# A change to a kernel

A Trainium2 kernel in raw Bass. Each change is traced through the code before it is run; then its result is given, and at the end why.

## The inputs

From the reference program:

~~~python
D_MODEL = 1024
BATCH = 1
SEQ = 256
DEPTH = 1
HEAD_DIM = 64
N_HEADS_MOBA = 8
N_HEADS_SB = 8
MOBA_WIDTH = N_HEADS_MOBA * HEAD_DIM
SB_WIDTH = N_HEADS_SB * HEAD_DIM
N_BRANCHES = 2
IN_WIDTH = 3 * MOBA_WIDTH + 3 * SB_WIDTH + N_BRANCHES * D_MODEL
MOBA_BLOCK = 256
MOBA_TOPK = 3
MOBA_Q_CHUNK = 16
SB_Q_BLOCK = 128
D_FF = 2816
CONV_WIDTH = 3
REL_BUCKETS = 32
REL_MAX_DIST = 128
NORM_EPS = 1e-6
NEG_INF = -1e30
DEPTH_2 = 2
GRID_W = 64
CTX_LEN = 256
EPS = 1e-6
A_WIDTH = D_MODEL // 2
A_CONV_W = 31
B_GROUPS = 4
B_WIDTH = D_MODEL // 2
B_GROUP_DIM = B_WIDTH // B_GROUPS
C_WIDTH = D_MODEL // 2
C_CONV_W = 3
N_Q_HEADS = (D_MODEL // 2) // HEAD_DIM
N_KV_HEADS = max(N_Q_HEADS // 4, 1)
Q_GROUP = N_Q_HEADS // N_KV_HEADS
ATT_WIDTH = N_Q_HEADS * HEAD_DIM
KV_WIDTH = N_KV_HEADS * HEAD_DIM
WINDOW = 128
BLOCK = 128
ROPE_BASE = 10000.0
NEG_INF_2 = -1e30
EVEN_IN = 3 * A_WIDTH + 2 * B_WIDTH
EVEN_MIX = A_WIDTH + B_WIDTH
ODD_MIX = C_WIDTH + ATT_WIDTH
def setup_inputs(seed=0):
    out = dict(first_inputs(seed))
    for name, value in second_inputs(seed + 1).items():
        if name != "x":
            out[name + "_2"] = value
    return out
def setup_inputs(seed=0):
    import zlib
    import numpy as np
    out = dict(_drawn_inputs(seed))
    spreads = {}
    factors = {'b_conv': 4.628,
     'ctx_2': 16.248,
     'c_ctx_2': 7.575,
     'e_norm_2': 8.0,
     'e_b_mod_2': 5.238,
     'e_a_conv_b_2': 8.0,
     'e_a_ln_g_2': 8.0,
     'e_a_ln_b_2': 8.0,
     'e_a_pw_b_2': 8.0,
     'o_norm_2': 7.673,
     'o_b_mod_2': 3.637,
     'o_sink_2': 8.0,
     'final_norm_2': 8.43}
    for name, (base, spread) in spreads.items():
        noise = np.random.default_rng([zlib.crc32(name.encode()), seed]).standard_normal(out[name].shape)
        drawn = base * np.exp(spread * noise) if base else spread * noise
        out[name] = __import__('jax').numpy.asarray(drawn.astype(out[name].dtype))
    for name, factor in factors.items():
        out[name] = (out[name] * factor).astype(out[name].dtype)
    return out
~~~

## The kernel

This version passes the check below. Parts that the changes do not touch are left out, as marked.

~~~python
import numpy as np
from contextlib import ExitStack
import concourse.bass as bass
from concourse import mybir
F32 = mybir.dt.float32
F32R = mybir.dt.float32r
BF16 = mybir.dt.bfloat16
ALU = mybir.AluOpType
ACT = mybir.ActivationFunctionType
AX_X = mybir.AxisListType.X
P = 128
T = 256
D = 1024
KT = D // P
HD = 64
NH = 8
FF_STEPS = 11
CHUNK = 2048
RAW = 4
SPL = 3
EPS = 1e-6
NEG = -1e30
BIG = 3.0e38
QK = 0.125
LIN_QKV, LIN_GATE, LIN_BR, LIN_OUT, LIN_FFN = 0, 12, 20, 24, 28
LIN_EIN = LIN_FFN + 3 * FF_STEPS
LIN_PW = LIN_EIN + 10
LIN_EOUT = LIN_PW + 1
LIN_OIN = LIN_EOUT + 4
LIN_OOUT = LIN_OIN + 13
N_LIN = LIN_OOUT + 4
OIN_PARTS = {u: [(u, 0), (u, 1)] if u < 4 else [(4 + (u - 4) // 2, u % 2)] for u in range(16)}
OIN_CHUNK = {u: parts[-1][0] for u, parts in OIN_PARTS.items() if parts[-1][1] == 1}
MOD_FIRST = 8
N_MOD = 48
LIN_OPEN = 1
ADA_SC_M, ADA_SH_M, ADA_GT_M, ADA_SH_F, ADA_SC_F, ADA_GT_F = 0, 4, 8, 12, 16, 20
E_SC, E_SH, E_GT, O_SC, O_SH, O_GT = 24, 28, 32, 36, 40, 44
CONV_W = 31
CONV_VECTOR = {2: [(0, 0, 13)], 3: [(0, 13, 25)], 4: [(0, 25, 31), (2, 0, 4)], 5: [(2, 4, 16)], 6: [(2, 16, 28)],
               7: [(2, 28, 31), (3, 0, 14)], 8: [(3, 14, 31)]}
CONV_SCALAR = {2: [(1, 0, 7)], 3: [(1, 7, 14)], 4: [(1, 14, 21)], 5: [(1, 21, 28)], 6: [(1, 28, 31), (3, 0, 6)],
               7: [(3, 6, 17)], 8: [(3, 17, 28)], 9: [(3, 28, 31)]}
PRODS = 3
def stream_order():
    order = [("lin", 0)] + [("mod", m) for m in range(MOD_FIRST)]
    m = MOD_FIRST
    for j in range(LIN_BR + 3):
        order += [("lin", j)] if j else []
        n = int(j % 3 == 2) if j < LIN_GATE else 0 if j == LIN_GATE else 2 if j < LIN_BR - 1 else 1
        order += [("mod", m + k) for k in range(n)]
        m += n
    order += [("lin", j) for j in range(LIN_BR + 3, LIN_FFN + 1)]
    order += [("mod", m), ("lin", LIN_FFN + 1)]
    m += 1
    for i in range(FF_STEPS - 1):
        j = LIN_FFN + 2 + 3 * i
        order += [("lin", j), ("lin", j + 1), ("mod", m), ("lin", j + 2)]
        m += 1
    order += [("lin", LIN_EIN - 1)]
    for j in range(LIN_EIN, N_LIN):
        n = int(LIN_EIN + 2 <= j < LIN_EIN + 4 or LIN_EOUT < j < LIN_EOUT + 4 or LIN_OIN + 4 <= j < LIN_OIN + 8)
        order += [("mod", m + k) for k in range(n)]
        m += n
        order += [("lin", j)]
    assert m == N_MOD
    return order
ORDER = stream_order()
RAW_OF_LIN = [0] * N_LIN
RAW_OF_MOD = [0] * N_MOD
for _r, (_kind, _n) in enumerate(ORDER):
    (RAW_OF_LIN if _kind == "lin" else RAW_OF_MOD)[_n] = _r
VEC_SIZES = [("mod_bias", 4 * N_MOD), ("g_mix", 8), ("g_ffn", 8), ("g_final", 8),
# ... lines 74 to 76 left out
VEC = {}
# ... lines 78 to 81 left out
N_VEC = _at
# ... lines 83 to 87 left out
def mod_col(m, t, v):
    return 4 * m + 2 * t + v
def build(nc, xs_d, cond_d, vec_d, rel_d, w_d, fw_d, c0_d, c1_d, c2_d, c3_d, diff_d, out_d):
    ctx = ExitStack()
    with ctx:
        def sb(name, shape, dt=F32):
            return ctx.enter_context(nc.sbuf_tensor(name, shape, dt))
        sems = {}
        def sem(name):
            if name not in sems:
                sems[name] = ctx.enter_context(nc.semaphore(name))
            return sems[name]
# ... lines 100 to 116 left out
        arena = sb("arena", [P, 10496])
        att = sb("att", [P, 7 * 384])
        rstd = sb("rstd", [P, 2 * T])
        bank = [ctx.enter_context(nc.psum_tensor(f"bank{i}", [P, 512], F32)) for i in range(4)]
        wide = ctx.enter_context(nc.psum_tensor("wide", [P, 4, 512], F32))
# ... lines 122 to 129 left out
        TREV = 3
# ... lines 131 to 145 left out
        UW = T + 30
        u_pad = arena[:, 0:4 * 2 * UW].rearrange("p (t s n) -> p t s n", t=4, s=2)
        b_val = arena[:, 2304:4352].rearrange("p (t n) -> p t n", n=512)
        sgate = arena[:, 4352:8448].rearrange("p (t n) -> p t n", n=512)
        conv = arena[:, 8448:10496].rearrange("p (t n) -> p t n", n=512)
        ln_tmp = arena[:, 0:2048].rearrange("p (t n) -> p t n", n=512)
        glu = arena[:, 4352:5376].rearrange("p (t n) -> p t n", n=512)
        y_b = b_val
        four = [att[:, 0:512], att[:, 512:1024]]
        conv_prod = [att[:, 1024 + 512 * n:1536 + 512 * n] for n in range(PRODS)]
        q_raw = arena[:, 0:1024]
        q_rot = arena[:, 1024:2048].rearrange("p (t n) -> p t n", n=T)
        k_all = arena[:, 2048:2560]
        k_raw = arena[:, 2560:2816]
        v_tok = arena[:, 3072:3584].rearrange("p (t n) -> p t n", n=P)
        rot_tmp = arena[:, 3584:4608]
        ccx = arena[:, 4608:4608 + 4 * 258].rearrange("p (t n) -> p t n", n=258)
        cb = arena[:, 5696:6720].rearrange("p (t n) -> p t n", n=T)
        cg_ag = arena[:, 6720:8768].rearrange("p (t n) -> p t n", n=T)
        y_c = arena[:, 0:1024].rearrange("p (t n) -> p t n", n=T)
        c3 = arena[:, 9472:9472 + N_C3]
        rope_cos, rope_sin, swap, band = c3[:, 0:256], c3[:, 256:512], c3[:, 512:640], c3[:, 640:896]
        w_prob = [att[:, 0:512], att[:, 512:1024]]
        w_pt = [att[:, 1024:1536], att[:, 1536:2048]]
        def col(name, i):
            return vec[:, bass.ds(VEC[name] + i, 1)]
        def modc(m, t, v=0):
            return modv[:, mod_col(m, t, v):mod_col(m, t, v) + 1]
        def shift_col(base, k, v=0):
            return modc(base + k // 2, k % 2, v)
        def conv_part(t, k, engine):
            acc, src = conv[:, t, :].rearrange("p (s n) -> p s n", s=2), u_pad[:, t, :, k:k + T]
            if t == 3:
                s = 0 if engine == "vector" else 1
                acc, src = acc[:, s, :], src[:, s, :]
            return acc, src
        def mod_row(base, v):
            return modv[:, 4 * base:4 * base + 16].rearrange("p (k v) -> p k v", v=2)[:, :, v]
        class Steps:
            def __init__(self, eng, name):
                self.eng, self.sem, self.base, self.off = eng, sem(name), 0, 0
            def mark(self, ins):
                self.base += 1
                ins.then_inc(self.sem, 1)
            def value(self):
                return self.off + self.base
            def wait(self):
                self.eng.wait_ge(self.sem, self.value())
            def enter(self, i, per):
                self.off, self.per, self.start = i * per, per, self.base
            def leave(self, count):
                assert self.base - self.start == self.per, (self.base, self.start, self.per)
                self.base = self.start + self.per * count
                self.off = 0
        NORMS = {"mix": (0, 0, 0, (ADA_SH_M, 0), 0), "even_ctx": (1, 1, 24, (E_SH, 1), 24),
# ... lines 201 to 203 left out
        def square_tmp(name):
            return gain_sq if name == "odd_ctx" else norm_tmp
        def squares_before(n):
            return KT * (n + (n > 3))
        block = ctx.enter_context(nc.Block())
        @block.sync
        def _(sp):
            def load(r, slot, freed=None):
                if freed is not None:
                    sp.wait_ge(sem("lo_done" if freed[0] == "lin" else "mod_done"), freed[1] + 1)
                src = w_d[bass.ds(r, 1), :, :].rearrange("a p n -> (a p) n")
                sp.dma_start(raw[:, slot, :], src).then_inc(sem(f"arrived{slot}"), 16)
            for r in range(MOD_FIRST + 4):
                load(r, r % RAW, ORDER[r - RAW] if r >= RAW else None)
# ... lines 218 to 236 left out
        def _(pool):
            pool.memset(zeros[:, :], 0.0).then_inc(sem("zeros_set"), 1)
            for h in range(NH):
                pool.wait_ge(sem("sb_ln"), h + 1)
                pool.wait_ge(sem("sb_relu"), h + 1)
                nc.gpsimd.tensor_tensor(sb_r, sb_r, sb_t, ALU.add).then_inc(sem("sb_sum"), 1)
                pool.wait_ge(sem("sb_sum"), h + 1)
                nc.gpsimd.tensor_tensor(sb_r, sb_r, past, ALU.mult).then_inc(sem("sb_kept"), 1)
            def product(c):
                pool.wait_ge(sem("gelu_done"), c + 1)
                pool.wait_ge(sem("value_conv"), c + 1)
                nc.gpsimd.tensor_tensor(cv, cv, cg, ALU.mult).then_inc(sem("ffn_mult"), 1)
                pool.wait_ge(sem("g_hi_done"), c + 1)
                nc.gpsimd.tensor_tensor(g_lo[:, :, :], cv, g_hi[:, :, :].bitcast(F32), ALU.subtract).then_inc(sem("g_lo_done"), 1)
            product(0)
            with pool.Fori(0, FF_STEPS - 1) as i:
                product(i + 1)
            pool.wait_ge(sem("ffn_down_evac"), 8)
            pool.memset(u_pad[:, :, :, 0:15], 0.0).then_inc(sem("pads_set"), 1)
            pool.memset(u_pad[:, :, :, 15 + T:UW], 0.0).then_inc(sem("pads_set"), 1)
            n = 0
            for t in (1, 3):
                pool.wait_ge(sem("conv_opened"), 1 if t == 1 else 2)
                for k in range(1, CONV_W):
                    acc, _ = conv_part(t, k, "scalar")
                    pool.wait_ge(sem("prod_ready"), n + 1)
                    if n:
                        pool.wait_ge(sem("prod_used"), n)
                    prod = conv_prod[n % PRODS]
                    prod = prod.rearrange("p (s n) -> p s n", s=2) if t == 1 else prod[:, 0:T]
                    nc.gpsimd.tensor_tensor(acc, acc, prod, ALU.add).then_inc(sem("prod_used"), 1)
                    n += 1
            for g in range(4):
                pool.wait_ge(sem("y_b_raw"), g + 1)
                pool.wait_ge(sem("ein_evac"), 10)
                nc.gpsimd.tensor_tensor(y_b[:, g, :], y_b[:, g, :], sgate[:, 4 + g, :], ALU.mult).then_inc(sem("y_b"), 1)
        @block.scalar
        def _(act):
            me = Steps(act, "act_steps")
            act.dma_start(cond_ada, bass.AP(cond_d.tensor, 0, [[0, P], [1, D]])).then_inc(sem("cond_ada_loaded"), 16)
            act.dma_start(rel[0:32, :], rel_d).then_inc(sem("rel_loaded"), 16)
# ... lines 278 to 281 left out
            def split(j, slot=None, rslot=None, arrived=None):
                if isinstance(j, int):
                    if j >= N_LIN:
                        return
                    r = RAW_OF_LIN[j]
                    slot, rslot, arrived = j % SPL, r % RAW, 16 * (r // RAW + 1)
                act.wait_ge(sem(f"arrived{rslot}"), arrived)
                if not isinstance(j, int) or j >= SPL:
                    act.wait_ge(sem("lin_done"), LIN_OPEN + j - (SPL - 1))
                nc.scalar.copy(w_hi[:, slot, :], raw[:, rslot, :]).then_inc(sem("hi_done"), 1)
            preloads = []
            def preload(func):
                preloads.append(func)
                c = 39 + len(preloads)
                me.mark(nc.scalar.activation(small[:, c:c + 1], eps_col, func))
            def squares(name, ready):
                n, s = NORMS[name][:2]
                preload(ACT.Ln)
                for k in range(KT):
                    for sname, v in ready(k):
                        act.wait_ge(sem(sname), v)
                    nc.scalar.activation(square_tmp(name)[:, k, :], xs[:, k, s * T:(s + 1) * T],
                                         ACT.Square).then_inc(sem("squares"), 1)
            def rstd_of(name):
                n, s = NORMS[name][:2]
                act.wait_ge(sem("sumsq"), n + 1)
                out = rstd[:, s * T:(s + 1) * T]
                me.mark(nc.scalar.activation(out, bank[2 + s][:, s * T:(s + 1) * T], ACT.Ln, bias=EPS_AP, scale=1.0 / D))
                me.wait()
                nc.scalar.activation(out, out, ACT.Exp, scale=-0.5).then_inc(sem("rstd_ready"), 1)
            def shift_hi(name):
                n, s, _, (sh, v), before = NORMS[name]
                for k in range(KT):
                    act.wait_ge(sem("normed"), before + k + 1)
                    nc.scalar.activation(h_hi[:, k, s * T:(s + 1) * T], norm_tmp[:, k, :], ACT.Identity,
                                         bias=shift_col(sh, k, v), scale=1.0).then_inc(sem("norm_hi"), 1)
            eps_col = small[:, 63:64]
            eps2_col = small[:, 59:60]
            EPS_AP = eps_col
# ... lines 321 to 328 left out
            def load_trev(h):
                act.dma_start(trev[:, h % TREV, :], bass.AP(diff_d.tensor, 384 * h, [[1, P], [1, T]])
                              ).then_inc(sem(f"trev_loaded{h % TREV}"), 16)
# ... lines 332 to 344 left out
                    act.wait_ge(sem("lin_done"), LIN_OPEN + j + 1)
# ... lines 346 to 350 left out
            for h in range(NH + 1):
# ... lines 352 to 380 left out
                if h:
                    act.wait_ge(sem("sb_min"), h)
                    if h >= 2:
                        act.wait_ge(sem("pv_done"), h - 1)
                    nc.scalar.activation(aw, sb_e, ACT.Exp, scale=QK).then_inc(sem("aw_ready"), 1)
                if h < NH:
                    me.wait()
                    nc.scalar.activation(sb_t, sb_t, ACT.Ln, bias=1.0).then_inc(sem("sb_ln"), 1)
                    if h:
                        act.wait_ge(sem("e_done"), h)
                    nc.scalar.activation(sb_r, wide[:, 2, 0:384], ACT.Relu, scale=QK).then_inc(sem("sb_relu"), 1)
                    split(j + 2)
                if h < NH:
                    act.wait_ge(sem("lin_done"), LIN_OPEN + j + 1)
# ... lines 395 to 422 left out
            def conv_first(which, dst, c):
                for t in range(2):
                    tile = 2 * c + t + (22 if which else 0)
                    nc.scalar.activation(dst[:, t, :], bank[which][:, t * T:(t + 1) * T], ACT.Identity,
                                         bias=col("b_conv", tile), scale=col("w_conv", 88 + tile)).then_inc(sem("tap2"), 1)
            split(LIN_FFN + 2)
            act.wait_ge(sem("lin_done"), LIN_OPEN + LIN_FFN + 1)
            conv_first(0, cv, 0)
            split(LIN_FFN + 3)
            act.wait_ge(sem("lin_done"), LIN_OPEN + LIN_FFN + 2)
# ... lines 433 to 441 left out
                act.wait_ge(sem("lin_done"), LIN_OPEN + j + 1)
# ... lines 443 to 445 left out
                act.wait_ge(sem("lin_done"), LIN_OPEN + j + 2)
# ... lines 447 to 451 left out
                act.wait_ge(sem("lin_done"), LIN_OPEN + j + 3)
# ... lines 453 to 455 left out
            for k in range(KT):
                act.wait_ge(sem("ffn_down_evac"), k + 1)
                nc.scalar.activation(norm_tmp[:, k, :], xs[:, k, 0:T], ACT.Square).then_inc(sem("squares"), 1)
                nc.scalar.activation(gain_sq[:, k, :], xs[:, k, 0:T], ACT.Square,
                                     scale=col("g_final", k)).then_inc(sem("squares"), 1)
            act.wait_ge(sem("sumsq"), 4)
            nc.scalar.activation(rstd[:, 0:T], bank[2][:, 0:T], ACT.Ln, bias=EPS_AP,
                                 scale=1.0 / D).then_inc(sem("sumsq_read"), 1)
            act.wait_ge(sem("both_sums"), 1)
            me.mark(nc.scalar.activation(rstd2, rstd2, ACT.Ln, bias=eps2_col, scale=1.0 / D))
            me.wait()
            me.mark(nc.scalar.activation(rstd2, rstd2, ACT.Exp, scale=-0.5))
            nc.scalar.activation(rstd[:, 0:T], rstd[:, 0:T], ACT.Exp, scale=-0.5).then_inc(sem("rstd_ready"), 1)
            shift_hi("even_x")
            shift_hi("even_ctx")
# ... lines 471 to 473 left out
            def chunk_banks(i):
                b = 2 * (i % 2)
                return wide[:, b:b + 2, :]
            def fourier_evac(g):
                for s in range(2):
                    act.wait_ge(sem("four_a"), 2 * g + s + 1)
                    if g:
                        act.wait_ge(sem("four_b"), g)
                    nc.scalar.copy(four[s], bank[2 * s][:, :]).then_inc(sem("four_ready"), 1)
            def fourier_out(g):
                act.wait_ge(sem("four_b"), g + 1)
                nc.scalar.copy(y_b[:, g, :], bank[1][:, :]).then_inc(sem("y_b_raw"), 1)
            n_prod = 0
            for i in range(10):
                split(LIN_EIN + i + 2)
                for t, k0, k1 in CONV_SCALAR.get(i, ()):
                    act.wait_ge(sem("glu_done"), 1 if t == 1 else 2)
                    act.wait_ge(sem("pads_set"), 2)
                    for k in range(k0, k1):
                        acc, src = conv_part(t, k, "scalar")
                        if k == 0:
                            nc.scalar.activation(acc, src, ACT.Identity, bias=col("a_conv_b", t),
                                                 scale=col("a_conv_w", t)).then_inc(sem("conv_opened"), 1)
                            continue
                        if n_prod >= PRODS:
                            act.wait_ge(sem("prod_used"), n_prod - PRODS + 1)
                        prod = conv_prod[n_prod % PRODS]
                        prod = prod.rearrange("p (s n) -> p s n", s=2) if t == 1 else prod[:, 0:T]
                        nc.scalar.activation(prod, src, ACT.Copy,
                                             scale=col("a_conv_w", 4 * k + t)).then_inc(sem("prod_ready"), 1)
                        n_prod += 1
                act.wait_ge(sem("lin_done"), LIN_OPEN + LIN_EIN + i + 1)
                src = chunk_banks(i)
                if i < 4 and i % 2 == 0:
                    ins = nc.scalar.copy(u_pad[:, i:i + 2, :, 15:15 + T], src.rearrange("p t (s n) -> p t s n", s=2))
                elif i < 4:
                    if i == 3:
                        act.wait_ge(sem("glu_done"), 1)
                    ins = nc.scalar.activation(glu, src, ACT.Sigmoid)
                elif i < 6:
                    ins = nc.scalar.copy(b_val[:, 2 * (i - 4):2 * (i - 4) + 2, :], src)
                else:
                    t = 2 * (i - 6)
                    ins = nc.scalar.activation(sgate[:, t:t + 2, :], src, ACT.Silu)
                ins.then_inc(sem("ein_evac"), 1)
                if i >= 7:
                    fourier_out(i - 7)
                if i >= 6:
                    fourier_evac(i - 6)
            fourier_out(3)
            preload(ACT.Ln)
            for t in range(4):
                act.wait_ge(sem("centered"), t + 1)
                nc.scalar.activation(ln_tmp[:, t, :], conv[:, t, :], ACT.Square).then_inc(sem("ln_squares"), 1)
            act.wait_ge(sem("ln_sumsq"), 1)
            me.mark(nc.scalar.activation(rstd[:, :], bank[3][:, :], ACT.Ln, bias=EPS_AP, scale=1.0 / 512))
            me.wait()
            nc.scalar.activation(rstd[:, :], rstd[:, :], ACT.Exp, scale=-0.5).then_inc(sem("ln_rstd"), 1)
            preload(ACT.Silu)
            silu_at = []
            for t in range(5):
# ... lines 535 to 539 left out
                if t:
                    act.wait_ge(me.sem, silu_at[t - 1])
                    nc.scalar.copy(h_hi[:, t - 1, :], conv[:, t - 1, :]).then_inc(sem("u_hi"), 1)
            split(LIN_PW + 2)
            for t in range(4):
                act.wait_ge(sem("y_a"), t + 1)
                nc.scalar.copy(h_hi[:, 4 + t, :], ln_tmp[:, t, :]).then_inc(sem("y_hi"), 1)
            act.wait_ge(sem("lin_done"), LIN_OPEN + LIN_PW + 1)
# ... lines 548 to 563 left out
                act.wait_ge(sem("lin_done"), LIN_OPEN + j + 1)
# ... lines 565 to 570 left out
            def window_pt(u):
                act.wait_ge(sem("wt_done"), u + 1)
                if u >= 2:
                    act.wait_ge(sem("wpv_done"), u - 1)
                nc.scalar.copy(w_pt[u % 2], bank[2 + u % 2][:, :]).then_inc(sem("wpt_ready"), 1)
            for u in range(18):
# ... lines 577 to 579 left out
                if u < 16:
# ... lines 581 to 587 left out
                    nc.scalar.activation(small[:, 33 + 2 * (u % 2):34 + 2 * (u % 2)], nb, ACT.Exp, scale=1.0,
                                         bias=col("sink", t + 4 * b)).then_inc(sem("wexp"), 1)
                if c is not None:
                    act.wait_ge(sem("lin_done"), LIN_OPEN + LIN_OIN + 3 + c + 1)
                    src = wide[:, c % 2, :].rearrange("p (t n) -> p t n", n=T)
                    if c < 4 and c % 2 == 0:
                        nc.scalar.copy(ccx[:, c:c + 2, 1:1 + T], src).then_inc(sem("oin_evac"), 1)
                    elif c in (4, 5):
                        nc.scalar.copy(cb[:, 2 * c - 8:2 * c - 6, :], src).then_inc(sem("oin_evac"), 1)
                    elif c >= 6:
                        nc.scalar.copy(cg_ag[:, 2 * (c - 6):2 * (c - 6) + 2, :], src).then_inc(sem("oin_evac"), 1)
                if 1 <= u < 17:
                    window_pt(u - 1)
# ... lines 601 to 613 left out
        def _(dve):
# ... lines 615 to 623 left out
                    dve.wait_ge(sem("lin_done"), LIN_OPEN + j - (SPL - 1))
# ... lines 625 to 635 left out
            def mods_before(j):
                r, mods = RAW_OF_LIN[j] - 1, []
                while r > MOD_FIRST and ORDER[r][0] == "mod":
                    mods.insert(0, ORDER[r][1])
                    r -= 1
                return mods
            def mod_static(m, j):
                r = RAW_OF_MOD[m]
                mod(m, r % RAW, 16 * (r // RAW + 1), j, j % SPL)
            def split(j, slot=None, rslot=None, mod_before=None, done=0):
                if isinstance(j, int):
                    if j >= N_LIN:
                        return
                    slot, rslot = j % SPL, RAW_OF_LIN[j] % RAW
                if isinstance(j, int):
                    for mod_before in mods_before(j)[done:]:
                        mod_static(mod_before, j)
                    mod_before = (mods_before(j) or [None])[-1]
                if mod_before is not None:
                    dve.wait_ge(sem("mod_done"), mod_before + 1)
                dve.wait_ge(sem("hi_done"), j + 1)
                nc.vector.tensor_tensor(w_lo[:, slot, :], raw[:, rslot, :], w_hi[:, slot, :].bitcast(F32),
                                        ALU.subtract).then_inc(sem("lo_done"), 1)
            def coefficients(at, gain, scale_cols):
                nc.vector.scalar_tensor_tensor(coef[:, at:at + 8], scale_cols, 1.0, vec[:, VEC[gain]:VEC[gain] + 8],
                                               ALU.add, ALU.mult).then_inc(sem("coef_ready"), 1)
            batches = []
            def mod_bias(m0, m1):
                one = m0 < E_SC or m0 >= O_GT
                dve.wait_ge(sem("mod_done"), m1)
                a, b = 4 * m0, 4 * m1
                dst, bias = modv[:, a:b], vec[:, VEC["mod_bias"] + a:VEC["mod_bias"] + b]
                if one:
                    dst, bias = (z.rearrange("p (c v) -> p c v", v=2)[:, :, 0] for z in (dst, bias))
                nc.vector.tensor_tensor(dst, dst, bias, ALU.add).then_inc(sem("mod_biased"), 1)
                batches.append(m1)
                dve.wait_ge(sem("mod_biased"), len(batches))
            def norm(name, coefs_before, rstd_of=None):
                n, s, at, (sh, v), before = NORMS[name]
                if rstd_of is None:
                    rstd_of = rstd[:, s * T:(s + 1) * T]
                dve.wait_ge(sem("rstd_ready"), n + 1)
                dve.wait_ge(sem("coef_ready"), coefs_before)
                for k in range(KT + 2):
                    if k < KT:
                        nc.vector.scalar_tensor_tensor(norm_tmp[:, k, :], xs[:, k, s * T:(s + 1) * T],
                                                       coef[:, at + k:at + k + 1], rstd_of,
                                                       ALU.mult, ALU.mult).then_inc(sem("normed"), 1)
                    if k >= 2:
                        dve.wait_ge(sem("norm_hi"), before + k - 1)
                        nc.vector.scalar_tensor_tensor(h_lo[:, k - 2, s * T:(s + 1) * T], norm_tmp[:, k - 2, :],
                                                       shift_col(sh, k - 2, v),
                                                       h_hi[:, k - 2, s * T:(s + 1) * T].bitcast(F32),
                                                       ALU.add, ALU.subtract).then_inc(sem("norm_lo"), 1)
            nc.vector.memset(rel[32:33, :], 1.0).then_inc(sem("rel_one"), 1)
            nc.vector.memset(small[:, 59:60], EPS * EPS).then_inc(sem("eps_set"), 1)
# ... lines 692 to 747 left out
            for i in range(4):
                split(LIN_BR + i + 2)
                n, two = i // 2, i % 2
                dve.wait_ge(sem("lin_done"), LIN_OPEN + LIN_BR + i + 1)
# ... lines 752 to 756 left out
                if not two:
                    nc.vector.tensor_tensor(m, src, g, ALU.mult).then_inc(sem("br_evac"), 1)
                else:
                    if n:
                        dve.wait_ge(sem("mixed"), n)
                    nc.vector.tensor_tensor(mix2, src, g, ALU.mult).then_inc(sem("br_evac"), 1)
                    dve.wait_ge(sem("br_evac"), i + 1)
                    nc.vector.tensor_tensor(m, m, mix2, ALU.add).then_inc(sem("mixed"), 1)
                    dve.wait_ge(sem("mixed_hi"), n + 1)
                    nc.vector.tensor_tensor(h_lo[:, 4 * n:4 * n + 4, 0:T], m.rearrange("p (k n) -> p k n", n=T),
                                            h_hi[:, 4 * n:4 * n + 4, 0:T].bitcast(F32),
                                            ALU.subtract).then_inc(sem("mixed_lo"), 1)
            for i in range(4):
                split(LIN_OUT + i + 2)
                dve.wait_ge(sem("lin_done"), LIN_OPEN + LIN_OUT + i + 1)
                for t in range(2):
                    k = 2 * i + t
                    nc.vector.scalar_tensor_tensor(xs[:, k, 0:T], bank[i % 2][:, t * T:(t + 1) * T], shift_col(ADA_GT_M, k),
                                                   xs[:, k, 0:T], ALU.mult, ALU.add).then_inc(sem("out_evac"), 1)
            norm("ffn", 2)
            def conv_taps(which, dst, c):
# ... lines 778 to 783 left out
                for t in range(2):
# ... lines 785 to 787 left out
                    if t == 0:
                        me.mark(ins)
                ins.then_inc(sem("gate_conv" if which else "value_conv"), 1)
            split(LIN_FFN + 2)
            conv_taps(0, cv, 0)
# ... lines 793 to 813 left out
            for k in range(KT):
# ... lines 815 to 818 left out
                        dve.wait_ge(sem("lin_done"), LIN_OPEN + LIN_EIN)
                nc.vector.scalar_tensor_tensor(xs[:, k, 0:T], wide[:, k // 2, (k % 2) * T:(k % 2 + 1) * T],
                                               shift_col(ADA_GT_F, k), xs[:, k, 0:T], ALU.mult,
                                               ALU.add).then_inc(sem("ffn_down_evac"), 1)
            dve.wait_ge(sem("sumsq"), 4)
            me.mark(nc.vector.tensor_copy(rstd2, bank[3][:, 0:T]))
            me.wait()
            dve.wait_ge(sem("sumsq_read"), 1)
            nc.vector.scalar_tensor_tensor(rstd2, bank[2][:, 0:T], EPS, rstd2, ALU.mult, ALU.add).then_inc(sem("both_sums"), 1)
            norm("even_x", 5, rstd_of=rstd2)
            norm("even_ctx", 5)
            taps = 0
            for i in range(10):
                split(LIN_EIN + i + 2)
                if i == 0:
                    for k in range(KT):
                        nc.vector.scalar_tensor_tensor(xs[:, k, 0:T], xs[:, k, 0:T], col("g_final", k), rstd[:, 0:T],
                                                       ALU.mult, ALU.mult).then_inc(sem("final_scaled"), 1)
                if i in (2, 4):
                    dve.wait_ge(sem("ein_evac"), i)
                    dst = u_pad[:, i - 2:i, :, 15:15 + T]
                    nc.vector.tensor_tensor(dst, dst, glu.rearrange("p t (s n) -> p t s n", s=2),
                                            ALU.mult).then_inc(sem("glu_done"), 1)
                for t, k0, k1 in CONV_VECTOR.get(i, ()):
                    dve.wait_ge(sem("glu_done"), 1 if t == 0 else 2)
                    dve.wait_ge(sem("pads_set"), 2)
                    for k in range(k0, k1):
                        acc, src = conv_part(t, k, "vector")
                        if k == 0:
                            ins = nc.vector.tensor_scalar(acc, src, col("a_conv_w", t), col("a_conv_b", t), ALU.mult, ALU.add)
                        else:
                            dve.wait_ge(sem("conv_tap"), taps)
                            ins = nc.vector.scalar_tensor_tensor(acc, src, col("a_conv_w", 4 * k + t), acc, ALU.mult, ALU.add)
                        ins.then_inc(sem("conv_tap"), 1)
                        taps += 1
            dve.wait_ge(sem("ln_sum"), 1)
            for t in range(4):
                nc.vector.scalar_tensor_tensor(conv[:, t, :], bank[2][:, :], -1.0 / 512, conv[:, t, :],
                                               ALU.mult, ALU.add).then_inc(sem("centered"), 1)
            dve.wait_ge(sem("ln_rstd"), 1)
            for t in range(6):
                if t < 4:
                    nc.vector.tensor_tensor(conv[:, t, :], conv[:, t, :], rstd[:, :], ALU.mult).then_inc(sem("ln_scaled"), 1)
                if t >= 2:
                    dve.wait_ge(sem("u_hi"), t - 1)
                    nc.vector.tensor_tensor(h_lo[:, t - 2, :], conv[:, t - 2, :], h_hi[:, t - 2, :].bitcast(F32),
                                            ALU.subtract).then_inc(sem("u_lo"), 1)
            for t in range(4):
# ... lines 867 to 869 left out
                    dve.wait_ge(sem("lin_done"), LIN_OPEN + LIN_PW + 1)
                nc.vector.scalar_tensor_tensor(ln_tmp[:, t, :], wide[:, t, :], col("pw_b", t), sgate[:, t, :],
                                               ALU.add, ALU.mult).then_inc(sem("y_a"), 1)
                dve.wait_ge(sem("y_hi"), t + 1)
                nc.vector.tensor_tensor(h_lo[:, 4 + t, :], ln_tmp[:, t, :], h_hi[:, 4 + t, :].bitcast(F32),
# ... lines 875 to 880 left out
            for i in range(4):
                split(LIN_EOUT + i + 2)
                dve.wait_ge(sem("lin_done"), LIN_OPEN + LIN_EOUT + i + 1)
                for t in range(2):
                    for s in range(2):
# ... lines 886 to 889 left out
                        nc.vector.scalar_tensor_tensor(xs[:, k, c], wide[:, 2 * (i % 2) + t, c], shift_col(E_GT, k, s),
                                                       xs[:, k, c], ALU.mult, ALU.add).then_inc(sem("eout_evac"), 1)
            mod_bias(36, 44)
            coefficients(32, "o_norm", mod_row(O_SC, 0))
# ... lines 894 to 909 left out
            me.wait()
            nc.vector.tensor_tensor(q_rot.rearrange("p t n -> p (t n)"), q_raw, rot_tmp, ALU.add).then_inc(sem("roped"), 1)
            me.mark(nc.vector.tensor_tensor(k_raw, k_raw, rope_cos, ALU.mult))
            dve.wait_ge(sem("roped"), 1)
            me.mark(nc.vector.tensor_tensor(rot_tmp[:, 0:T], bank[2][:, 0:T], rope_sin, ALU.mult))
            me.wait()
            nc.vector.tensor_tensor(k_all[:, 0:T], k_raw, rot_tmp[:, 0:T], ALU.add).then_inc(sem("roped"), 1)
            for u in range(16):
                c = OIN_CHUNK.get(u)
# ... lines 919 to 927 left out
                    dve.wait_ge(sem("lin_done"), LIN_OPEN + LIN_OIN + 3 + c + 1)
# ... lines 929 to 965 left out
            for i in range(4):
                split(LIN_OOUT + i + 2)
                dve.wait_ge(sem("lin_done"), LIN_OPEN + LIN_OOUT + i + 1)
                for t in range(2):
                    k = 2 * i + t
                    nc.vector.scalar_tensor_tensor(xs[:, k, 0:T], bank[i % 2][:, t * T:(t + 1) * T], shift_col(O_GT, k),
                                                   xs[:, k, 0:T], ALU.mult, ALU.add).then_inc(sem("oout_evac"), 1)
            dve.wait_ge(sem("rstd_ready"), 7)
            for k in range(KT):
# ... lines 975 to 977 left out
        def _(pe):
            mm = nc.tensor.matmul
            ident, ones = c0[:, 0:P], c0[:, P:2 * P]
            def triple(out, w, x, start, stop, skip=False):
                for n, (a, b) in enumerate(((0, 0), (0, 1), (1, 0))):
                    last = mm(out, w[a], x[b], start=start and n == 0, stop=stop and n == 2, skip_group_check=skip)
                return last
            def whl(slot, a, n):
                return w_hi[:, slot, a:a + n], w_lo[:, slot, a:a + n]
            def hhl(k, a, n):
                return h_hi[:, k, a:a + n], h_lo[:, k, a:a + n]
            def features(j, slot, outs, a, n, order=None, ready=None):
                pe.wait_ge(sem("lo_done"), j + 1)
                order = order or [(k, k) for k in range(KT)]
                for m in range(2):
                    for i, (k, hk) in enumerate(order):
                        if ready and m == 0:
                            ready(hk)
                        last = triple(outs[m], whl(slot, 256 * k + P * m, P), hhl(hk, a, n), i == 0, i == KT - 1)
                last.then_inc(sem("lin_done"), 1)
            def tokens(j, slot, outs, a):
                pe.wait_ge(sem("lo_done"), j + 1)
                for m in range(2):
                    for k in range(KT):
                        last = triple(outs[m], hhl(k, a + P * m, P), whl(slot, 256 * k, 256), k == 0, k == KT - 1)
                last.then_inc(sem("lin_done"), 1)
            def halves(b):
                return b[:, 0:T], b[:, T:2 * T]
            def sum_squares(name):
                n, s = NORMS[name][:2]
                if n and s == 0:
                    pe.wait_ge(sem("rstd_ready"), n)
                for k in range(KT):
                    pe.wait_ge(sem("squares"), squares_before(n) + k + 1)
                    last = mm(bank[2 + s][:, s * T:(s + 1) * T], ones, square_tmp(name)[:, k, :], start=(k == 0), stop=(k == KT - 1))
                    if n == 0 and k == 0:
                        last.then_inc(sem("lin_done"), LIN_OPEN)
                last.then_inc(sem("sumsq"), 1)
            def tile_ready(name):
                return lambda k: pe.wait_ge(sem("norm_lo"), NORMS[name][4] + k + 1)
# ... lines 1018 to 1022 left out
            def qkv_step(i, n):
                j = 6 * i + n
                if not isinstance(i, int) or j >= 2:
                    pe.wait_ge(sem("proj_evac"), j - 1)
                if n < 4:
                    features(j, n % SPL, halves(bank[n % 2]), 0, T, ready=tile_ready("mix") if j == 0 else None)
                else:
                    tokens(j, n % SPL, halves(bank[n % 2]), 0)
# ... lines 1031 to 1033 left out
            def q_of(h, branch, a, b):
                t, p0 = h // 2, HD * (h % 2)
                return proj[p0:p0 + HD, 6 * branch + t // 2, (t % 2) * T + a:(t % 2) * T + b]
            def k_of(h, branch, a, b):
                t, p0 = h // 2, HD * (h % 2)
                return proj[p0:p0 + HD, 6 * branch + 2 + t // 2, (t % 2) * T + a:(t % 2) * T + b]
            def v_of(h, branch, m):
                return proj[:, 6 * branch + 4 + h // 4, m * T + (h % 4) * HD:m * T + (h % 4 + 1) * HD]
            def weighted_values(h):
                pe.wait_ge(sem("pt_ready"), h + 1)
                pe.wait_ge(sem("aw_ready"), h + 1)
                if h >= 2 and h % 2 == 0:
                    pe.wait_ge(sem("att_lo"), h // 2)
                p0 = HD * (h % 2)
                for branch, w in ((0, pt[h % 2]), (1, aw)):
                    c = branch * T
                    mm(wide[p0:p0 + HD, 3, c:c + T], v_of(h, branch, 0), w[:, 0:T], start=True, stop=False)
                    last = mm(wide[p0:p0 + HD, 3, c + P:c + T], v_of(h, branch, 1), w[:, T:T + P], start=False, stop=True)
                last.then_inc(sem("pv_done"), 1)
            pe.wait_ge(sem("proj_evac"), 12)
            pe.wait_ge(sem("c1_loaded"), 16)
            def transposed_probs(h):
                pe.wait_ge(sem("prob_ready"), h + 1)
                if h:
                    pe.wait_ge(sem("pt_ready"), h)
                nc.tensor.transpose(wide[:, 1, 0:128], prob[:, 0:128], ident)
                nc.tensor.transpose(wide[:, 1, 128:256], prob[:, 128:256], ident)
                nc.tensor.transpose(wide[:, 1, 256:384], prob[:, 256:384], ident).then_inc(sem("pt_done"), 1)
            def stick_exponents(h):
                pe.wait_ge(sem("sb_kept"), h + 1)
                if h:
                    pe.wait_ge(sem("sb_min"), h)
                e = bank[2]
                mm(e[:, 0:256], k_of(h, 1, 0, 128), q_of(h, 1, 0, 256), start=True, stop=False)
                mm(e[:, 0:256], tri8, sb_r[:, 0:256], start=False, stop=False)
                mm(e[:, 128:256], all8, sb_r[:, 256:384], start=False, stop=True)
                mm(e[:, 256:384], k_of(h, 1, 128, 256), q_of(h, 1, 128, 256), start=True, stop=False)
                mm(e[:, 256:384], tri8, sb_r[:, 256:384], start=False, stop=True).then_inc(sem("e_done"), 1)
# ... lines 1072 to 1107 left out
                last.then_inc(sem("lin_done"), 1)
# ... lines 1109 to 1119 left out
            def down(j, slot, c):
                pe.wait_ge(sem("lo_done"), j + 1)
                pe.wait_ge(sem("g_lo_done"), c + 1)
                for k in range(2):
                    for m in range(KT):
                        last = triple(wide[:, m // 2, (m % 2) * T:(m % 2 + 1) * T], whl(slot, 1024 * k + P * m, P),
                                      (g_hi[:, k, :], g_lo[:, k, :]), False, True, skip=True)
                last.then_inc(sem("lin_done"), 1)
# ... lines 1128 to 1154 left out
            def fourier_a(g):
                if g:
                    pe.wait_ge(sem("four_ready"), 2 * g)
                else:
                    pe.wait_ge(sem("fold_ready"), 2)
                    pe.wait_ge(sem("ein_evac"), 6)
                for s in range(2):
                    for lt in range(2):
                        last = mm(bank[2 * s][:, lt * T:(lt + 1) * T], b_val[:, g, s * T + lt * P:s * T + (lt + 1) * P],
                                  fold[:, g, :, :].rearrange("p c n -> p (c n)"), start=True, stop=True)
                    last.then_inc(sem("four_a"), 1)
            def fourier_b(g):
                pe.wait_ge(sem("four_ready"), 2 * g + 2)
                if g:
                    pe.wait_ge(sem("y_b_raw"), g)
                for s in range(2):
                    for q, (part, table) in enumerate(((0, cos_l), (1, sin_l))):
                        for lt in range(2):
                            last = mm(bank[1][:, s * T:(s + 1) * T], four[s][:, lt * T + part * P:lt * T + (part + 1) * P],
                                      table[:, lt, :], start=(q == 0 and lt == 0), stop=(q == 1 and lt == 1))
                last.then_inc(sem("four_b"), 1)
# ... lines 1176 to 1179 left out
                    pe.wait_ge(sem("ein_evac"), i - 1)
# ... lines 1181 to 1189 left out
                                last = triple(wide[:, m, s * T:(s + 1) * T], whl(j % SPL, 256 * k + P * m, P),
                                              hhl(k, s * T, T), k == 0, k == KT - 1)
                    last.then_inc(sem("lin_done"), 1)
                if i >= 7:
                    fourier_b(i - 7)
                if i >= 6:
                    fourier_a(i - 6)
            fourier_b(3)
            pe.wait_ge(sem("four_ready"), 8)
            for n, t in enumerate((0, 2, 1, 3)):
                if t != 1:
                    pe.wait_ge(sem("conv_tap"), CONV_W * {0: 1, 2: 2, 3: 3}[t])
                if t in (1, 3):
                    pe.wait_ge(sem("prod_used"), (CONV_W - 1) * (1 if t == 1 else 2))
                last = mm(bank[2][:, :], ones, conv[:, t, :], start=(n == 0), stop=(n == 3))
            last.then_inc(sem("ln_sum"), 1)
            for t in range(4):
                pe.wait_ge(sem("ln_squares"), t + 1)
                last = mm(bank[3][:, :], ones, ln_tmp[:, t, :], start=(t == 0), stop=(t == 3))
            last.then_inc(sem("ln_sumsq"), 1)
            pe.wait_ge(sem("lo_done"), LIN_PW + 1)
            pe.wait_ge(sem("ein_evac"), 10)
            for m in range(4):
                for k in range(4):
# ... lines 1214 to 1240 left out
            last.then_inc(sem("lin_done"), 1)
# ... lines 1242 to 1261 left out
                    last.then_inc(sem("lin_done"), 1)
# ... lines 1263 to 1266 left out
            def unit(u):
                return (u // 2) % 4, u // 8, u % 2
# ... lines 1269 to 1329 left out
    scale = 1.0 / np.sqrt(T * P)
# ... lines 1331 to 1348 left out
def k8(w):
    n = w.shape[1] // 256
    return list(w.reshape(8, P, n, 256).transpose(2, 1, 0, 3).reshape(n, P, CHUNK))
def transposed(w):
    n = w.shape[1] // 256
    return list(w.T.reshape(n, 2, P, 1024).transpose(0, 2, 1, 3).reshape(n, P, CHUNK))
def k4(w):
    n = w.shape[1] // 512
    return list(w.reshape(4, P, n, 512).transpose(2, 1, 0, 3).reshape(n, P, CHUNK))
def k2(w):
    n = w.shape[0] // 256
    return list(w.reshape(n, 2, P, 1024).transpose(0, 2, 1, 3).reshape(n, P, CHUNK))
def tiles(v):
    return v.reshape(-1, P).T
def rows(m):
    return np.concatenate([tiles(r) for r in m], 1)
def kernel(**inputs):
# ... lines 1366 to 1410 left out
    bias = [ba[D:2 * D], ba[:D], ba[2 * D:3 * D], ba[3 * D:4 * D], ba[4 * D:5 * D], ba[5 * D:]]
    for b in (a["e_b_mod_2"][0], a["o_b_mod_2"][0]):
        bias += [b[D:2 * D], b[:D], b[2 * D:]]
    bias = np.repeat(tiles(np.concatenate(bias)), 2, axis=1)
# ... lines 1415 to 1427 left out
    aps = [nc.dram_tensor("in_" + k, v.shape, F32, kind="ExternalInput").ap() for k, v in arrays.items()]
    diff = nc.dram_tensor("diff", (8, 384), F32).ap()
    out = nc.dram_tensor("out", (P, KT, T), F32, kind="ExternalOutput").ap()
# ... lines 1431 to 1434 left out
~~~

## The check

Each version is built for the chip and then run in the instruction-level simulator with its race detector on. The run must end, and the outputs must be finite and agree with the reference within bounds. A version can fail by a data race, a semaphore race, a deadlock, NaN or inf, wrong values, a read of memory that it has not written, or a refusal by the build. The simulator fills memory that was never written with NaN and refuses most reads of bytes that still belong to an earlier tile.

## Change 1, to the kernel above

~~~diff
--- before.py
+++ after.py
@@ -37,11 +37,8 @@
 ADA_SC_M, ADA_SH_M, ADA_GT_M, ADA_SH_F, ADA_SC_F, ADA_GT_F = 0, 4, 8, 12, 16, 20
 E_SC, E_SH, E_GT, O_SC, O_SH, O_GT = 24, 28, 32, 36, 40, 44
 CONV_W = 31
-CONV_VECTOR = {2: [(0, 0, 13)], 3: [(0, 13, 25)], 4: [(0, 25, 31), (2, 0, 4)], 5: [(2, 4, 16)], 6: [(2, 16, 28)],
-               7: [(2, 28, 31), (3, 0, 14)], 8: [(3, 14, 31)]}
-CONV_SCALAR = {2: [(1, 0, 7)], 3: [(1, 7, 14)], 4: [(1, 14, 21)], 5: [(1, 21, 28)], 6: [(1, 28, 31), (3, 0, 6)],
-               7: [(3, 6, 17)], 8: [(3, 17, 28)], 9: [(3, 28, 31)]}
-PRODS = 3
+CONV_TAPS = [(t + d, k) for t in (0, 2) for k in range(CONV_W) for d in range(2)]
+CONV_AFTER = {2: (0, 11), 3: (11, 22), 4: (22, 32), 5: (32, 43), 6: (43, 54), 7: (54, 65), 8: (65, 76), 9: (76, 124)}
 def stream_order():
     order = [("lin", 0)] + [("mod", m) for m in range(MOD_FIRST)]
     m = MOD_FIRST
@@ -152,7 +149,6 @@
         glu = arena[:, 4352:5376].rearrange("p (t n) -> p t n", n=512)
         y_b = b_val
         four = [att[:, 0:512], att[:, 512:1024]]
-        conv_prod = [att[:, 1024 + 512 * n:1536 + 512 * n] for n in range(PRODS)]
         q_raw = arena[:, 0:1024]
         q_rot = arena[:, 1024:2048].rearrange("p (t n) -> p t n", n=T)
         k_all = arena[:, 2048:2560]
@@ -173,12 +169,8 @@
             return modv[:, mod_col(m, t, v):mod_col(m, t, v) + 1]
         def shift_col(base, k, v=0):
             return modc(base + k // 2, k % 2, v)
-        def conv_part(t, k, engine):
-            acc, src = conv[:, t, :].rearrange("p (s n) -> p s n", s=2), u_pad[:, t, :, k:k + T]
-            if t == 3:
-                s = 0 if engine == "vector" else 1
-                acc, src = acc[:, s, :], src[:, s, :]
-            return acc, src
+        def conv_part(t, k):
+            return conv[:, t, :].rearrange("p (s n) -> p s n", s=2), u_pad[:, t, :, k:k + T]
         def mod_row(base, v):
             return modv[:, 4 * base:4 * base + 16].rearrange("p (k v) -> p k v", v=2)[:, :, v]
         class Steps:
@@ -254,18 +246,6 @@
             pool.wait_ge(sem("ffn_down_evac"), 8)
             pool.memset(u_pad[:, :, :, 0:15], 0.0).then_inc(sem("pads_set"), 1)
             pool.memset(u_pad[:, :, :, 15 + T:UW], 0.0).then_inc(sem("pads_set"), 1)
-            n = 0
-            for t in (1, 3):
-                pool.wait_ge(sem("conv_opened"), 1 if t == 1 else 2)
-                for k in range(1, CONV_W):
-                    acc, _ = conv_part(t, k, "scalar")
-                    pool.wait_ge(sem("prod_ready"), n + 1)
-                    if n:
-                        pool.wait_ge(sem("prod_used"), n)
-                    prod = conv_prod[n % PRODS]
-                    prod = prod.rearrange("p (s n) -> p s n", s=2) if t == 1 else prod[:, 0:T]
-                    nc.gpsimd.tensor_tensor(acc, acc, prod, ALU.add).then_inc(sem("prod_used"), 1)
-                    n += 1
             for g in range(4):
                 pool.wait_ge(sem("y_b_raw"), g + 1)
                 pool.wait_ge(sem("ein_evac"), 10)
@@ -483,25 +463,8 @@
             def fourier_out(g):
                 act.wait_ge(sem("four_b"), g + 1)
                 nc.scalar.copy(y_b[:, g, :], bank[1][:, :]).then_inc(sem("y_b_raw"), 1)
-            n_prod = 0
             for i in range(10):
                 split(LIN_EIN + i + 2)
-                for t, k0, k1 in CONV_SCALAR.get(i, ()):
-                    act.wait_ge(sem("glu_done"), 1 if t == 1 else 2)
-                    act.wait_ge(sem("pads_set"), 2)
-                    for k in range(k0, k1):
-                        acc, src = conv_part(t, k, "scalar")
-                        if k == 0:
-                            nc.scalar.activation(acc, src, ACT.Identity, bias=col("a_conv_b", t),
-                                                 scale=col("a_conv_w", t)).then_inc(sem("conv_opened"), 1)
-                            continue
-                        if n_prod >= PRODS:
-                            act.wait_ge(sem("prod_used"), n_prod - PRODS + 1)
-                        prod = conv_prod[n_prod % PRODS]
-                        prod = prod.rearrange("p (s n) -> p s n", s=2) if t == 1 else prod[:, 0:T]
-                        nc.scalar.activation(prod, src, ACT.Copy,
-                                             scale=col("a_conv_w", 4 * k + t)).then_inc(sem("prod_ready"), 1)
-                        n_prod += 1
                 act.wait_ge(sem("lin_done"), LIN_OPEN + LIN_EIN + i + 1)
                 src = chunk_banks(i)
                 if i < 4 and i % 2 == 0:
@@ -827,7 +790,6 @@
             nc.vector.scalar_tensor_tensor(rstd2, bank[2][:, 0:T], EPS, rstd2, ALU.mult, ALU.add).then_inc(sem("both_sums"), 1)
             norm("even_x", 5, rstd_of=rstd2)
             norm("even_ctx", 5)
-            taps = 0
             for i in range(10):
                 split(LIN_EIN + i + 2)
                 if i == 0:
@@ -839,18 +801,17 @@
                     dst = u_pad[:, i - 2:i, :, 15:15 + T]
                     nc.vector.tensor_tensor(dst, dst, glu.rearrange("p t (s n) -> p t s n", s=2),
                                             ALU.mult).then_inc(sem("glu_done"), 1)
-                for t, k0, k1 in CONV_VECTOR.get(i, ()):
-                    dve.wait_ge(sem("glu_done"), 1 if t == 0 else 2)
+                for n in range(*CONV_AFTER.get(i, (0, 0))):
+                    t, k = CONV_TAPS[n]
+                    dve.wait_ge(sem("glu_done"), 1 if t < 2 else 2)
                     dve.wait_ge(sem("pads_set"), 2)
-                    for k in range(k0, k1):
-                        acc, src = conv_part(t, k, "vector")
-                        if k == 0:
-                            ins = nc.vector.tensor_scalar(acc, src, col("a_conv_w", t), col("a_conv_b", t), ALU.mult, ALU.add)
-                        else:
-                            dve.wait_ge(sem("conv_tap"), taps)
-                            ins = nc.vector.scalar_tensor_tensor(acc, src, col("a_conv_w", 4 * k + t), acc, ALU.mult, ALU.add)
-                        ins.then_inc(sem("conv_tap"), 1)
-                        taps += 1
+                    acc, src = conv_part(t, k)
+                    if k == 0:
+                        ins = nc.vector.tensor_scalar(acc, src, col("a_conv_w", t), col("a_conv_b", t), ALU.mult, ALU.add)
+                    else:
+                        dve.wait_ge(sem("conv_tap"), n - 1)
+                        ins = nc.vector.scalar_tensor_tensor(acc, src, col("a_conv_w", 4 * k + t), acc, ALU.mult, ALU.add)
+                    ins.then_inc(sem("conv_tap"), 1)
             dve.wait_ge(sem("ln_sum"), 1)
             for t in range(4):
                 nc.vector.scalar_tensor_tensor(conv[:, t, :], bank[2][:, :], -1.0 / 512, conv[:, t, :],
@@ -1196,12 +1157,9 @@
                     fourier_a(i - 6)
             fourier_b(3)
             pe.wait_ge(sem("four_ready"), 8)
-            for n, t in enumerate((0, 2, 1, 3)):
-                if t != 1:
-                    pe.wait_ge(sem("conv_tap"), CONV_W * {0: 1, 2: 2, 3: 3}[t])
-                if t in (1, 3):
-                    pe.wait_ge(sem("prod_used"), (CONV_W - 1) * (1 if t == 1 else 2))
-                last = mm(bank[2][:, :], ones, conv[:, t, :], start=(n == 0), stop=(n == 3))
+            for t in range(4):
+                pe.wait_ge(sem("conv_tap"), 2 * CONV_W * (t // 2 + 1) + t % 2 - 1)
+                last = mm(bank[2][:, :], ones, conv[:, t, :], start=(t == 0), stop=(t == 3))
             last.then_inc(sem("ln_sum"), 1)
             for t in range(4):
                 pe.wait_ge(sem("ln_squares"), t + 1)
~~~

### Trace

1. Hunks in order.
- Constants: `CONV_VECTOR`, `CONV_SCALAR` and `PRODS` give way to `CONV_TAPS` (124 pairs) and `CONV_AFTER`.
- Views: `conv_prod` (att columns 1024 to 2559) goes. `conv_part` loses its engine argument and its split of tile 3.
- Pool: the 60 accumulating adds go, with waits on `conv_opened`, `prod_ready` and `prod_used`.
- Scalar: the convolution block goes, with waits on `glu_done`, `pads_set` and `prod_used`.
- Vector: it now runs all taps of all four `conv` tiles, on `conv_tap`.
- Tensor: the sum into `bank[2]` takes tiles 0, 1, 2, 3 with new `conv_tap` values.

2. Tap table. `(t + d, k) for t in (0, 2) for k in range(CONV_W) for d in range(2)` gives n = 62*(t//2) + 2k + d.
- The first entries are (0,0), (1,0), (0,1), (1,1). n=61 is (1,30), n=62 is (2,0) and n=123 is (3,30).
- `CONV_AFTER` runs 0-11, 11-22, 22-32, 32-43, 43-54, 54-65, 65-76, 76-124. There is no gap and no repeat, so every tile gets 31 taps.

3. Does `dve.wait_ge(sem("conv_tap"), n - 1)` cover the accumulator's previous write?
- For n=2, tile 0's previous tap is n=0, whose completion makes the count 1, and the wait asks for 1.
- For n=64, (2,1), the previous tap is n=62, count 63, and the wait asks for 63.
- For n=123 the previous tap is n=121, count 122, and the wait asks for 122.
- The Trainium skill's VectorE page says that the pipeline drain alone does not make a read-after-write safe on that engine. Here the semaphore does. The neighbouring tap n-1 works on the other tile of the pair and may be in flight harmlessly.

4. Operands. `acc` is [P,2,256] and `src` is `u_pad[:, t, :, k:k + T]`, also [P,2,256]. At k=30 it ends at column 286, equal to UW. Scalars are [P,1] columns of `vec`. Tiles 0 and 2 used these same forms before, so tiles 1 and 3 add no new kind of operand. Bias `col("a_conv_b", t)` and weight `4 * k + t` match the removed scalar code.

5. Are the inputs ready?
- At i=2 the Vector engine waits for `ein_evac` 2 and multiplies tiles 0 and 1 (`glu_done` 1). Taps 0 to 10 wait for `glu_done` 1 and `pads_set` 2.
- Tiles 2 and 3 start at n=62 inside i=7. Their wait is `glu_done` 2, and its increment is issued at i=4 on the same queue. No tap waits for something queued behind it.

6. First writes of `conv` (arena 8448 to 10495). Tile 1 is now opened by Vector at i=2, after `ein_evac` 2. That evacuation follows `lin_done` for LIN_EIN+1, which the in-order TensorE queue raises after all FFN down matmuls. Those followed `g_lo_done`, so Pool's FFN reads are also behind it. This closes the accesses that the printed views allow to be checked. The earlier views of that range are left out.

7. Tensor thresholds: `2 * CONV_W * (t // 2 + 1) + t % 2 - 1`.
- t=0: 61, and tile 0's last tap n=60 makes 61.
- t=1: 62, for n=61.
- t=2: 123, for n=122.
- t=3: 124, for n=123.
- Each matches exactly. `start=(t == 0)` and `stop=(t == 3)` are one group over `bank[2]`. `four_ready` 8 still precedes it, so the scalar reads of `bank[2]` are over.

8. `ln_tmp` (arena 0 to 2047) lies over `u_pad`. Scalar writes its squares after `centered`, which follows `ln_sum`, which follows `conv_tap` 124. All tap reads are finished by then.

9. Pool without its adds reaches `y_b` sooner. It still waits for `y_b_raw` g+1 and `ein_evac` 10, which covers `sgate[:, 4 + g, :]`. `fourier_a(g)` read `b_val[:, g]` before `four_b` g+1, and `y_b_raw` comes after that. No order is lost here.

10. Removed scalar waits, one by one.
- `pads_set` guarded the scalar reads of `u_pad`, which are gone too. The scalar copies into columns 15 to 270 do not overlap the pads.
- `prod_used` guarded `conv_prod`, and later writes to that part of `att` no longer face Pool reads.
- `glu_done`: the old `CONV_SCALAR[6]` held (3, 0, 6), so Scalar executed `act.wait_ge(sem("glu_done"), 2)` at i=6, ahead of its evacuation. Did that wait protect anything else?

11. `glu = arena[:, 4352:5376]` and `sgate = arena[:, 4352:8448]` share a start. At i=6, t=0, so `nc.scalar.activation(sgate[:, t:t + 2, :], src, ACT.Silu)` writes columns 4352 to 5375, exactly all of `glu`. The last reader of `glu` is Vector's multiply at i=4, which raises `glu_done` to 2. The remaining scalar wait, `if i == 3: act.wait_ge(sem("glu_done"), 1)`, covers only the first multiply.

12. Can another chain order that read before the write?
- Scalar at i=6 waits for `lin_done` at LIN_OPEN+LIN_EIN+7, which is weight chunk LIN_EIN+6.
- That chunk needs `lo_done` LIN_EIN+7. Vector raises it in `split(LIN_EIN + i + 2)` at i=4, which stands before the i=4 multiply. The increment can fire while the multiply has not started.
- Vector's next `lo_done`, for LIN_EIN+7, does come after the multiply, but only chunk i=7 needs it.

13. Further chains.
- Scalar's `split(LIN_EIN + 8)` at i=6 waits for `lin_done` of chunk LIN_EIN+5 and for a raw arrival. By `stream_order` no mod lies between LIN_EIN+4 and LIN_EIN+8, so with RAW=4 the slot's previous holder is LIN_EIN+4, freed by Vector's split at i=2. That is earlier still.
- Tensor's printed `pe.wait_ge(sem("ein_evac"), i - 1)` comes from Scalar and carries nothing from Vector. `fourier_out` starts at i=7.
- Part of Tensor's loop head is left out, and the printed lines show no `glu_done` wait there.

14. Consequence: Vector's read of `glu` for tiles 2 and 3 and Scalar's write of `sgate[:, 0:2, :]` have no ordering path in the printed code. In likely timing two matmul chunks separate them, so values would probably stay right. The missing edge is nevertheless visible to a detector that follows semaphores.

15. Weighing. Tap counts, sum thresholds and the `ln_tmp` reuse all close, and no wait cycle appears. The single fault found is the lost `glu_done` 2 wait ahead of the i=6 write over `glu`. The forecast is a data race on arena columns 4352 to 5375. The remaining doubt is whether the detector reports a pair that lies well apart in time.

Verdict before the run: it fails with a data race (chance of passing: 27 in 100).

### Result

The version failed with a data race.

~~~text
RaceCondition: Single-core race (core 0)
WRITE(arena) without proper synchronization with prior op READ(arena) which is DVE instruction #466, but this WRITE is only synchronized with DVE instructions through #465.
Prior Instruction I-2276 : DVE TensorTensor wait:S[ein_evac]>=4 out=[dt.float32@arena_set+1159:[[10496, 128], [286, 4], [1, 256]]] in=[dt.float32@arena_set+1159:[[10496, 128], [286, 4], [1, 256]], dt.float32@arena_set+4352:[[10496, 128], [1, 1024]]] op=AluOpType.mult  update:S[glu_done]++1
Current Instruction I-1057 : ACT Activation wait:S[lin_done]>=69 out=[dt.float32@arena_set+4352:[[10496, 128], [1, 1024]]] in=[dt.float32@wide_set:[[2048, 128], [1, 1024]], 0, 1, 0] func=ActivationFunctionType.Silu  update:S[ein_evac]++1
~~~

## Trying a fix

Steps 10 to 12 found this. I-1057 is the i=6 Silu write at arena 4352; I-2276 is Vector's second `glu` multiply, DVE #466, past the covered #465. Deleting Scalar's `glu_done` 2 wait set it off; the repair restores it beside the overlapping write, the only one needing it.

~~~diff
--- before.py
+++ after.py
@@ -478,4 +478,6 @@
                 else:
                     t = 2 * (i - 6)
+                    if i == 6:
+                        act.wait_ge(sem("glu_done"), 2)
                     ins = nc.scalar.activation(sgate[:, t:t + 2, :], src, ACT.Silu)
                 ins.then_inc(sem("ein_evac"), 1)
~~~

`glu_done` reaches 2 only when Vector's i=4 multiply has completed, so the Silu write is ordered after that read. The multiply needs `ein_evac` 4, which Scalar raises before i=6, so the new wait closes no cycle. No buffer or count changes. The remaining risk is a second lost edge that the first race hid, perhaps in left-out lines; the tap counts, sum thresholds and `ln_tmp` reuse were found to close, so passing is likely. Chance of passing: 88 in 100.

The patched version passed the check.

The pass confirms that the restored wait orders the Silu write after the second `glu` multiply and shows that the check finds no second fault behind the race; the patched version was not run on a chip. The patch cures the fault: the edge is a real semaphore order and takes back no other part of the change. It gives up only the unsafe overlap of that read and write.

## Why change 1 failed

Engines are ordered only through semaphores, as the Trainium skill's architecture page states. Before the change, Scalar's convolution block held the `glu_done` wait for `(3, 0, 6)` at i=6, ahead of the Silu, so it guarded the reuse of `glu` as well as the taps.

On a chip nothing guarantees the order either. The multiply directly follows the split, though, and the Silu waits for a full chunk of matmuls, so damage looks unlikely (not run).

The trace in hindsight. The right cause was reached before the run; steps 10, 11 and 12 decided it, and they hold. Step 13's "no `glu_done` wait there" rested on a partly left-out Tensor loop head, and step 6 on unseen earlier views. Step 13's "carries nothing from Vector" is too broad: Scalar waits for `glu_done` 1 at i=3, so `ein_evac` 4 and later counts carry Vector's first multiply, though at i=6 not yet the second. Step 14's "two matmul chunks separate them" was a timing guess. The result settles step 15's doubt: the detector reports the pair by missing order. The patched version's pass supports, in the simulator, the tap waits, sum thresholds and `ln_tmp` reuse closed in steps 3, 7 and 8.

To carry over. When work moves off an engine and its block is deleted, take each wait in that block and check whether a later read, write or signal on the same engine, here a write that reuses aliased columns, relied on it. A semaphore raised by an instruction ahead of the reader does not cover the reader.
